# A change to a kernel

A Trainium2 kernel in raw Bass. Each change is traced through the code before it is run; then its result is given, and at the end why.

## The inputs

From the reference program:

~~~python
D_MODEL = 1024
BATCH = 1
SEQ = 512
DEPTH = 2
N_MIXERS = 2
N_LRU_LAYERS = (DEPTH + 1) // 2
N_FOX_LAYERS = DEPTH // 2
EPS = 1e-6
LRU_WIDTH = 1536
LRU_BLOCKS = 12
LRU_BLOCK_W = LRU_WIDTH // LRU_BLOCKS
CONV_WIDTH = 4
LRU_C = 8.0
FOX_HEADS = 16
FOX_HEAD_DIM = 64
FOX_WIDTH = FOX_HEADS * FOX_HEAD_DIM
Q_BLOCK = 128
NEG_INF = -1e30
D_CONV = D_MODEL
CONV_WIDTH_2 = 3
RET_HEADS = 4
RET_QK_DIM = 128
RET_V_DIM = 256
RET_QK = RET_HEADS * RET_QK_DIM
RET_V = RET_HEADS * RET_V_DIM
CHUNK = 128
ROPE_BASE = 10000.0
D_FF = 4 * D_MODEL
MAX_START = 1024
IN_SIZES = (D_CONV, D_CONV, D_CONV, RET_QK, RET_QK, RET_V, RET_V, D_MODEL, D_MODEL)
D_IN = 3 * D_CONV + 2 * RET_QK + 2 * RET_V + 2 * D_MODEL
_drawn_inputs = setup_inputs
def setup_inputs(seed=0):
    out = dict(first_inputs(seed))
    for name, value in second_inputs(seed + 1).items():
        if name != "x":
            out[name + "_2"] = value
    return out
def setup_inputs(seed=0):
    import zlib
    import numpy as np
    out = dict(_drawn_inputs(seed))
    spreads = {}
    factors = {'lru_ba': 8.0,
     'lru_bx': 8.0,
     'ret_norm_2': 7.135,
     'norm_final_2': 8.05,
     'norm_mlp_2': 3.457}
    for name, (base, spread) in spreads.items():
        noise = np.random.default_rng([zlib.crc32(name.encode()), seed]).standard_normal(out[name].shape)
        drawn = base * np.exp(spread * noise) if base else spread * noise
        out[name] = __import__('jax').numpy.asarray(drawn.astype(out[name].dtype))
    for name, factor in factors.items():
        out[name] = (out[name] * factor).astype(out[name].dtype)
    return out
~~~

## The kernel

This version passes the check below. Parts that the changes do not touch are left out, as marked.

~~~python
import math
from contextlib import ExitStack
import numpy as np
import concourse.bass as bass
from concourse import mybir
from concourse.alu_op_type import AluOpType as ALU
F32 = mybir.dt.float32
F32R = mybir.dt.float32r
BF16 = mybir.dt.bfloat16
I32 = mybir.dt.int32
ACT = mybir.ActivationFunctionType
AX_X = mybir.AxisListType.X
# ... lines 13 to 15 left out
DT = D // P
TT = SEQ // P
# ... lines 18 to 39 left out
V_NG = 0
V_FG = V_NG + 2 * DT
# ... lines 42 to 68 left out
    def __init__(self, kind, chunks=0, turns=0, incs=None, **args):
        self.kind, self.chunks, self.turns, self.args = kind, chunks, turns, args
        self.incs = incs or {}
class Loop:
    def __init__(self, name, count, body):
        self.name, self.count, self.body = name, count, body
SPLIT = {"a_hi": 4, "a_lo": 4}
INCS = {
    "prep": {}, "rates": {}, "enter": {},
    "norm": {"a_hi": DT // 2, "a_lo": DT // 2, "act_out": DT // 2, "vec": DT // 2},
    "x": {},
    "taps": {"act_out": 4},
    "conv": {"vec": 12, **SPLIT},
    "gates": {},
    "input_gate": {"act_out": 5, "vec": 4},
    "scan": {"vec": 3},
    "lru_gate": {"act_out": 4},
    "gate_mul": {"vec": 4, **SPLIT},
    "residual": {},
    "forget": {"act_out": 1, "vec": 22 + TT},
    "fq": {"act_out": 4, "vec": 4}, "fk": {"act_out": 4, "vec": 4}, "v": {},
    "first_head": {}, "attention": {}, "last_head": {},
    "fox_gate": {"act_out": 4, "vec": 4, **SPLIT},
    "squares": {"act_out": DT // 2, "vec": DT // 2},
    "renorm": {"act_out": DT + DT // 2 + 1, "vec": 2 * DT + DT // 2 + 1, "a_hi": DT, "a_lo": DT},
    "trig": {"act_out": 2, "vec": 19},
    "qk": {"act_out": 8, "vec": 10},
    "ret_scores": {},
    "ret_out": {"act_out": 1, "vec": TT + 7},
    "ret_turn": SPLIT,
    "g": {"act_out": 4},
    "gb": {"act_out": 4},
# ... lines 101 to 104 left out
    "ga": {"act_out": 4},
    "merge": {"vec": 4, **SPLIT},
    "up": {"vec": 4, **SPLIT},
    "final": {"act_out": 1, "vec": 1},
}
STATS = {"stats": 1, "sumsq_read": 1, "vec": 1 + TT}
def schedule():
    def s(kind, chunks=0, turns=0, stats=False, **args):
        incs = dict(INCS[kind])
        if stats:
            for k, v in STATS.items():
                incs[k] = incs.get(k, 0) + v
        return Step(kind, chunks, turns, incs, stats=stats, **args)
    def norm(gain):
        return [s("norm", gain=gain, part=0), s("norm", gain=gain, part=1)]
    def open_and_close(kind, *between, chunks=4, stats=False, **args):
        n = chunks // 2
        opening = s(kind, n, 0, part="open", **args)
        opening.incs = {}
        return [opening, *between, s(kind, n, 1, stats, part="close", **args)]
    def last_product(chunks, k, gain, **args):
        first, second = norm(gain)
        return [s("residual", chunks, 1, k=k, j=0, **args), first,
                s("residual", chunks, 1, k=k, j=1, **args), second]
    def gates(n):
        at = {"b": n // 2, "half": n % 2}
# ... lines 131 to 145 stand in the diff
                            *open_and_close("fox_gate", s("last_head"))]),
           s("residual", 4, 1, k="y", j=0), s("squares"), s("trig"),
           s("residual", 4, 1, k="y", j=1), s("renorm")]
    layer = [s("enter"),
             Loop("half", 2, [s("qk", 4, 1, True), s("v", 4, 1, to="ret"),
                              s("ret_scores", 0, 1, hh=0), s("ret_scores", 0, 1, hh=1),
                              s("ret_out", 0, 1, hh=0), s("ret_out", 0, 1, hh=1),
                              s("g", 4, 1), s("ret_turn", 0, 1)]),
             Loop("half", 2, [s("gb", 4, 1), s("ret_proj", 4, 1)]),
             Loop("half", 2, [s("cc", 4, 1), s("cu", 4, 1), s("cb", 4, 1), s("ga", 4, 1)]),
             s("merge", 4, 1, j=0), s("merge", 4, 1, j=1), *last_product(4, "m", "mlp"),
             Loop("quarter", 4, [s("up", 4, 1, True, j=0), s("up", 4, 1, j=1),
                                 s("residual", 4, 1, k="y", j=0), s("residual", 4, 1, k="y", j=1)]),
             *norm("next")]
    return lru + fox + [Loop("layer", LAYERS, layer), s("final")]
COUNTED = ("turn", "chunk", "used", "a_hi", "a_lo", "act_out", "vec", "stats", "sumsq_read", "halves")
def step_delta(step):
    out = {k: step.incs.get(k, 0) for k in COUNTED}
    out["turn"], out["chunk"] = step.turns, step.chunks
    out["used"] = step.chunks if step.args.get("part") == "open" else max(step.chunks - 1, 0)
    out["halves"] = step.kind == "last_head"
    return out
def delta(item):
    if isinstance(item, Step):
        return step_delta(item)
    total = {k: 0 for k in COUNTED}
# ... lines 172 to 174 left out
    return {k: v * item.count for k, v in total.items()}
class Tally:
# ... lines 177 to 181 left out
    def value(self, name, plus=0, times=1):
        out = times * self.fixed[name] + plus
        for _, var, per in self.loops:
            if per[name]:
                out = var * (times * per[name]) + out
        return out
    def var(self, name):
        return next(v for n, v, _ in reversed(self.loops) if n == name)
    def walk(self, eng, items, emit):
        for item in items:
# ... lines 192 to 199 left out
            assert per["chunk"] % RING == 0 and per["turn"] % 2 == 0
            before = dict(self.fixed)
            with eng.Fori(0, item.count) as i:
# ... lines 203 to 205 left out
            self.fixed = {k: before[k] + item.count * per[k] for k in COUNTED}
def build(nc, stream, xT, vecs, consts, positions, outT, cum_dram):
# ... lines 208 to 211 left out
    with ctx:
# ... lines 213 to 224 left out
        arena = sb("arena", [P, A_WORDS], F32)
# ... lines 226 to 278 left out
        def ft(n):
            return area(6144 + SEQ * n, SEQ)[0:HEADS, :]
# ... lines 281 to 299 left out
        evacuated = sem("evacuated")
        a_hi = sem("a_hi")
        a_lo = sem("a_lo")
        act_out = sem("act_out")
        vec = sem("vec")
# ... lines 305 to 324 left out
        def wait(eng, s, value):
            if not isinstance(value, int) or value > 0:
                eng.wait_ge(s, value)
# ... lines 328 to 367 left out
        def _(pe):
            T = Tally()
            def begin_turn(plus=0):
                wait(pe, evacuated, T.value("turn", 4 * (plus - 1), 4))
                if T.fresh_stats:
                    pe.wait_ge(sumsq_read, T.value("stats"))
                    T.fresh_stats = False
                return 4 * ((T.fixed["turn"] + plus) % 2)
            def product(step, tile, ready=None, tokens_out=False):
                part = step.args.get("part")
                set_ = 4 * (T.fixed["turn"] % 2) if part == "close" else begin_turn()
                k_at = KT * step.chunks if part == "close" else 0
                for c in range(step.chunks):
                    slot = (T.fixed["chunk"] + c) % RING
                    if step.args["stats"] and c == step.chunks - 1:
# ... lines 383 to 409 left out
            def statistics(set_):
                pe.wait_ge(vec, T.mark["sumsq"])
                wait(pe, evacuated, T.value("turn", 0, 4))
# ... lines 413 to 434 left out
            def conv(step):
                T.mark["xc", step.args["b"]] = T.value("a_lo", 4)
            def gate_mul(step):
# ... lines 438 to 452 left out
            def of_y(step):
                first = step.args.get("j", 0) == 0
                n_k = KT * step.chunks
                lru = step.args.get("k") == "lru"
                def slot(k):
                    if lru:
                        return 4 * step.args["b"] + k
                    return (8 + k if k < 4 else k - 4) if step.args.get("k") == "m" else k
                def ready(k):
                    if lru:
# ... lines 463 to 468 left out
                product(step, lambda k: (y_hi[:, slot(k), :], y_lo[:, slot(k), :]),
                        ready if step.kind == "residual" else all_ready)
# ... lines 471 to 483 left out
            def attention(step):
                half = T.var("half")
                def heads(count, plus=0):
                    return T.value("halves", plus, count * HEADS // 2)
# ... lines 488 to 495 left out
                        pe.matmul(out, q_hi[rows, pair, q_cols], k_hi[rows, pair, 0:n], start=True, stop=False)
                        pe.matmul(out, q_hi[rows, pair, q_cols], k_lo[rows, pair, 0:n], start=False, stop=False)
                        pe.matmul(out, q_lo[rows, pair, q_cols], k_hi[rows, pair, 0:n], start=False, stop=False)
                        pe.matmul(out, ones_b[0:3, :], cum_rows[0:3, half * (HEADS // 2) + hh, 0:n],
                                  start=False, stop=False)
                        pe.matmul(bank[t][:, t * P:n], ident_b[:, :], mask_b[:, :], start=False, stop=True)\
                            .then_inc(scores_ready, 1)
                def turn(hh):
                    pe.wait_ge(probs_ready, heads(5, 5 * hh + 5))
                    if hh:
                        pe.wait_ge(turned_act, heads(2, 2 * hh))
                        pe.wait_ge(turned_vec, heads(1, hh))
                    for j in range(TT):
                        for t in range(j, TT):
                            at = P * t * (t + 1) // 2 + P * j
                            mm = pe.transpose(turned_bank(j)[:, (t - j) * P:(t - j) * P + P],
                                              probs[:, hh % 2, at:at + P], ident[:, :])
                        if j != 2:
                            mm.then_inc(turned, 1)
                def values(hh):
                    rows = slice(HD * (hh % 2), HD * (hh % 2) + HD)
                    pe.wait_ge(turned_act, heads(2, 2 * hh + 2))
                    pe.wait_ge(turned_vec, heads(1, hh + 1))
                    if hh:
                        pe.wait_ge(o_copied, heads(1, hh))
                    for j in range(TT):
                        at, n = tri(j)
# ... lines 523 to 530 stand in the diff
                if step.kind == "attention":
                    for hh in range(HEADS // 2):
                        if hh + 1 < HEADS // 2:
# ... lines 534 to 539 stand in the diff
            def ret_scores(step):
                hh = step.args["hh"]
                set_ = begin_turn()
                if hh == 0:
                    pe.wait_ge(vec, T.value("vec"))
                for j in range(TT):
                    n = SEQ - P * j
                    pe.matmul(bank[set_ + j][:, 0:n], qk[:, 2 + hh, P * j:P * j + P], qk[:, hh, P * j:SEQ],
                              start=True, stop=True).then_inc(bank_ready, 1)
            def ret_out(step):
                hh = step.args["hh"]
                set_ = begin_turn()
                pe.wait_ge(evacuated, T.value("turn", -4, 4))
                for t in range(TT):
                    for j in range(t + 1):
                        at = tri(j)[0] + (t - j) * P
                        mm = pe.matmul(bank[set_ + t][:, 0:RV], st[:, hh, at:at + P],
                                       rv[:, j, hh * RV:hh * RV + RV], start=j == 0, stop=j == t)
                    mm.then_inc(bank_ready, 1)
            def ret_turn(step):
                set_ = begin_turn()
                pe.wait_ge(evacuated, T.value("turn", -4, 4))
                for n in range(4):
                    hh, f = n // 2, n % 2
                    for t in range(TT):
                        mm = pe.transpose(bank[set_ + n][:, t * P:t * P + P],
                                          st[:, hh, t * RV + f * P:t * RV + f * P + P], ident[:, :])
                    mm.then_inc(bank_ready, 1)
            def whole_norm(step):
                pe.wait_ge(vec, T.value("vec", DT // 2 if step.kind == "renorm" else 0))
                pe.wait_ge(evacuated, T.value("turn", 0, 4))
                pe.matmul(bank[4 * (T.fixed["turn"] % 2)][:, :], ones[:, :], sumsq[:, :], start=True, stop=True)\
# ... lines 572 to 577 left out
            kinds = {"prep": prep, "norm": norm, "x": of_h, "gates": gates, "lru_gate": of_h,
                     "residual": of_y, "forget": forget, "fq": of_h, "fk": of_h, "v": of_h,
                     "first_head": attention, "attention": attention, "last_head": attention,
                     "fox_gate": fox_gate, "renorm": whole_norm, "trig": nothing,
                     "rates": nothing, "enter": enter, "gate_mul": gate_mul, "conv": conv,
                     "taps": nothing, "input_gate": nothing, "scan": nothing, "squares": nothing,
                     "qk": of_h, "ret_scores": ret_scores, "ret_out": ret_out, "ret_turn": ret_turn,
                     "g": of_h, "gb": of_h, "ret_proj": of_y, "cc": of_h, "cu": of_h, "cb": of_h,
                     "ga": of_h, "merge": of_y, "up": of_h, "final": whole_norm}
            T.walk(pe, steps, lambda step: kinds[step.kind](step))
        def split_slots(T, step):
            for n in range(AHEAD, AHEAD + step.chunks):
                yield n, (T.fixed["chunk"] + n) % RING
        @block.scalar
        def _(act):
            T = Tally()
            A = nc.scalar
            part_before = [None]
            def split_ahead(step):
                opened = part_before[0] == "open"
                if step.chunks:
                    part_before[0] = step.args.get("part")
                for n, slot in split_slots(T, step):
                    if n == RING - 1 and not opened:
                        wait(act, bank_ready, T.value("turn", 0, 4))
                    else:
                        act.wait_ge(chunk_used, T.value("used", n - RING + 1))
                    loaded = 16 * ((T.fixed["chunk"] + n) // RING + 1)
                    for _, var, per in T.loops:
                        loaded = var * (16 * per["chunk"] // RING) + loaded
# ... lines 608 to 616 stand in the diff
                act.wait_ge(stats_ready, T.value("stats", 1))
                set_ = 4 * (T.fixed["turn"] % 2)
                if step.kind != "forget":
                    set_ = 4 - set_
                A.activation(rms[:, :], bank[set_ + 3][:, :], ACT.Sqrt, scale=1.0 / D,
                             bias=eps_t[:, 0:1]).then_inc(sumsq_read, 1)
            def hi(n, src, slot):
                A.activation(y_hi[:, slot, :], src, ACT.Copy).then_inc(a_hi, 1)
            def prep(step):
                for k in range(DT):
                    act.dma_start(x[:, k, :], xT[k * P:(k + 1) * P, :]).then_inc(x_in[k], 16)
                act.wait_ge(inputs_in, 64)
                act.wait_ge(consts_ready, CONSTS)
                act.wait_ge(raw_loaded[0], 16)
                A.activation(w_hi[:, 0, :], w_raw[:, 0, :], ACT.Copy).then_inc(hi_ready, 1)
            def rates(step):
                act.wait_ge(rates_v, 1)
                A.activation(small[:, 0:LT], small[:, 0:LT], ACT.Exp, scale=-1.0).then_inc(rates_a, 1)
            def gain_column(step, k):
                g = step.args["gain"]
                if isinstance(g, int):
                    return vec_t[:, g + k:g + k + 1]
                base = V_LAYER + {"next": L_COLS + L_MIX, "mlp": L_MLP}[g] + k
                return vec_t[:, bass.ds(T.var("layer") * L_COLS + base, 1)]
            def norm(step):
                first = T.fixed["turn"] == 0
                if step.args["part"] == 1 and not isinstance(step.args["gain"], int):
                    for i in range(DT // 2):
                        square(DT // 2 + i, i)
                    for i in range(DT // 2):
                        k = DT // 2 + i
                        A.activation(h_hi[:, k, :], x[:, k, :], ACT.Copy, scale=gain_column(step, k))\
                            .then_inc(a_hi, 1)
                    return
                for i in range(DT // 2):
                    k = step.args["part"] * DT // 2 + i
                    if first:
                        act.wait_ge(x_in[k], 16)
                    A.activation(h_hi[:, k, :], x[:, k, :], ACT.Copy, scale=gain_column(step, k))\
                        .then_inc(a_hi, 1)
                    square(k, i)
                    if first and k < AHEAD - 1:
                        act.wait_ge(raw_loaded[k + 1], 16)
                        A.activation(w_hi[:, k + 1, :], w_raw[:, k + 1, :], ACT.Copy).then_inc(hi_ready, 1)
            def square(k, i, before=0):
                if i >= 2:
                    act.wait_ge(vec, T.value("vec", before + i - 1))
                A.activation(xsq[:, i % 2, :], x[:, k, :], ACT.Square).then_inc(act_out, 1)
            def taps(step):
                b = step.args["b"]
# ... lines 667 to 672 stand in the diff
                b = step.args["b"]
                for n in range(4):
                    act.wait_ge(vec, T.value("vec", 8 + n + 1))
                    hi(n, xc[:, 4 * b + n, :], xc_slot(b, n))
            def gates(step):
                first = 4 * step.args["b"] + 2 * step.args["half"]
                set_ = 4 * (T.fixed["turn"] % 2)
                for q in range(2):
                    for n, (to, bias) in enumerate(((g_r, V_BA), (g_i, V_BX))):
                        banks(2 * q + n)
                        A.activation(to[:, q, :], bank[set_ + 2 * q + n][:, :], ACT.Sigmoid,
                                     bias=vec_t[:, bias + first + q:bias + first + q + 1]).then_inc(evacuated, 1)
            def input_gate(step):
                first = 4 * step.args["b"] + 2 * step.args["half"]
                if first == 0:
                    act.wait_ge(rates_v, RATES_V)
                for to, scale, func in ((g_t, rate, ACT.Tanh), (g_d, rate_m2, ACT.Exp)):
                    for q in range(2):
                        A.activation(to[:, q, :], g_r[:, q, :], func, scale=scale[:, first + q:first + q + 1])\
                            .then_inc(act_out, 1)
                act.wait_ge(vec, T.value("vec", 2))
                A.activation(g_t, g_t, ACT.Sqrt, scale=-1.0).then_inc(act_out, 1)
            def in_place(tile, func):
                for n in range(4):
                    act.wait_ge(evacuated, T.value("turn", n + 1, 4))
                    A.activation(tile(n), tile(n), func).then_inc(act_out, 1)
# ... lines 699 to 705 left out
            def gate_mul(step):
                b = step.args["b"]
                split_vec(lambda n: gate_t(b, n), lambda n: 4 * b + n, lambda n: n + 1)
            def hi_parts(raw, part):
                for n in range(4):
                    act.wait_ge(evacuated, T.value("turn", n + 1, 4))
                    A.activation(part[:, n, :], raw[:, n, :], ACT.Copy).then_inc(act_out, 1)
# ... lines 713 to 716 left out
            def forget(step):
                act.wait_ge(vec, T.value("vec", 1 + TT + 2))
                A.activation(quarter(1), quarter(1), ACT.Exp, scale=-1.0).then_inc(act_out, 1)
            def attention(step):
                def heads(count, plus=0):
                    return T.value("halves", plus, count * HEADS // 2)
# ... lines 723 to 747 left out
            def take_root():
                A.activation(rms[:, :], bank[4 * (T.fixed["turn"] % 2)][:, :], ACT.Sqrt, scale=1.0 / D,
                             bias=eps_t[:, 0:1]).then_inc(act_out, 1)
# ... lines 751 to 753 left out
            def renorm(step):
# ... lines 755 to 759 left out
                for k in range(DT):
# ... lines 761 to 763 left out
                    A.activation(xsq[:, k % 2, :], x[:, k, :], ACT.Square).then_inc(act_out, 1)
# ... lines 765 to 767 left out
            def trig(step):
                act.wait_ge(vec, T.value("vec", 10))
                A.activation(sin_t, area(1024, SEQ), ACT.Sin, scale=pcol[:, 1:2]).then_inc(act_out, 1)
                act.wait_ge(vec, T.value("vec", 19))
                A.activation(cos_t, area(1536, SEQ), ACT.Sin).then_inc(act_out, 1)
            def qk_step(step):
                vb = 1 + TT
                set_ = 4 * (T.fixed["turn"] % 2)
                for n in range(4):
# ... lines 777 to 779 left out
                    for a, b in ((0, RQK // 2), (RQK // 2, 0)):
                        A.activation(swap[a:a + RQK // 2, n % 2, :], bank[set_ + n][b:b + RQK // 2, :],
                                     ACT.Copy).then_inc(act_out, 1)
            def ret_out(step):
                act.wait_ge(vec, T.value("vec", TT + 6))
                A.activation(small[:, 72:76], small[:, 64:68], ACT.Sqrt, scale=1.0 / RV, bias=eps_t[:, 0:1])\
                    .then_inc(act_out, 1)
            def ret_turn(step):
                half = T.var("half")
                for n in range(4):
                    act.wait_ge(evacuated, T.value("turn", n + 1, 4))
# ... lines 791 to 806 left out
            def up(step):
                vb = 1 + TT if step.args["stats"] else 0
                split_vec(lambda n: up_t[:, n, :], lambda n: 4 * step.args["j"] + n, lambda n: vb + n + 1)
            def x_step(step):
                pass
            kinds = {"prep": prep, "norm": norm, "x": x_step, "gates": gates, "lru_gate": lru_gate,
                     "taps": taps, "conv": conv, "input_gate": input_gate, "squares": squares,
                     "forget": forget, "first_head": attention, "attention": attention,
                     "fox_gate": fox_gate, "fq": lambda step: hi_parts(fq, q_hi), "fk": lambda step: hi_parts(fk, k_hi),
                     "renorm": renorm, "trig": trig, "qk": qk_step, "ret_out": ret_out,
                     "rates": rates, "gate_mul": gate_mul,
                     "ret_turn": ret_turn, "g": g_step, "gb": gb_step, "ga": ga_step, "cb": cb_step,
                     "merge": merge, "up": up, "final": final}
            def emit(step):
                split_ahead(step)
                if step.kind in kinds and step.args.get("part") != "open":
                    join(step)
                    if step.args["stats"]:
                        statistics(step)
                    kinds[step.kind](step)
            T.walk(act, steps, emit)
        @block.vector
        def _(dve):
            T = Tally()
            V = nc.vector
            def split_ahead(step):
                for n, slot in split_slots(T, step):
                    dve.wait_ge(hi_ready, T.value("chunk", n + 1))
# ... lines 835 to 843 stand in the diff
                dve.wait_ge(vec, T.value("vec", n))
            def read(n):
                dve.wait_ge(evacuated, T.value("turn", n + 1, 4))
            def acted(n):
                dve.wait_ge(act_out, T.value("act_out", n))
            def the_bank(n):
                return bank[4 * (T.fixed["turn"] % 2) + n]
            def evacuate(tile):
                for n in range(4):
                    banks(n)
                    V.tensor_tensor(tile(n), the_bank(n)[:, :], rms[:, :], ALU.mult).then_inc(evacuated, 1)
            def split_lo(tile, slot):
                for n in range(4):
                    dve.wait_ge(a_hi, T.value("a_hi", n + 1))
                    V.tensor_tensor(y_lo[:, slot(n), :], tile(n), y_hi[:, slot(n), :].bitcast(F32),
                                    ALU.subtract).then_inc(a_lo, 1)
            def statistics():
                dve.wait_ge(sumsq_read, T.value("stats", 1))
                V.reciprocal(rms[:, :], rms[:, :]).then_inc(vec, 1)
                for t in range(TT):
                    got(1 + t)
                    V.tensor_tensor_reduce(junk[:, :], rms[:, t * P:t * P + P], ident[:, :], 1.0, 0.0,
                                           ALU.mult, ALU.add, rms_col[:, t:t + 1]).then_inc(vec, 1)
                got(1 + TT)
            def prep(step):
                V.memset(ones_b[:, :], 1.0).then_inc(consts_ready, 1)
# ... lines 870 to 881 left out
            def rates(step):
                count = [0]
                def link(ins):
                    count[0] += 1
                    ins.then_inc(rates_v, 1)
                    dve.wait_ge(rates_v, count[0])
                a = vec_t[:, V_AP:V_AP + LT]
                c0, c1, c2, c3 = (small[:, LT * n:LT * n + LT] for n in range(4))
                link(V.scalar_tensor_tensor(out=c0, in0=a, scalar=-1.0, in1=a, op0=ALU.mult, op1=ALU.max))
                dve.wait_ge(rates_a, 1)
                link(V.tensor_scalar(c1, c0, 2.0, None, ALU.add))
                link(V.reciprocal(c1, c1))
                link(V.tensor_tensor(c0, c0, c1, ALU.mult))
                link(V.tensor_tensor(c1, c0, c0, ALU.mult))
                link(V.tensor_scalar(c2, c1, ATANH[0], None, ALU.mult))
                for c in ATANH[1:] + [1.0]:
                    link(V.scalar_tensor_tensor(out=c2, in0=c2, scalar=c, in1=c1 if c < 1 else c0,
                                                op0=ALU.add, op1=ALU.mult))
                link(V.tensor_scalar(c3, a, -1.0, 0.0, ALU.mult, ALU.max))
                link(V.scalar_tensor_tensor(out=c3, in0=c2, scalar=2.0, in1=c3, op0=ALU.mult, op1=ALU.add))
                link(V.tensor_scalar(rate[:, :], c3, LRU_C / 2, None, ALU.mult))
                link(V.tensor_scalar(rate_m2[:, :], c3, -LRU_C, None, ALU.mult))
                assert count[0] == RATES_V, count
# ... lines 905 to 914 left out
                                       op1=ALU.subtract).then_inc(a_lo, 1)
            def add_square(k, square, last):
                acted(square)
                if k == 0:
                    V.tensor_copy(sumsq[:, :], xsq[:, 0, :]).then_inc(vec, 1)
                else:
                    got(last)
                    V.tensor_tensor(sumsq[:, :], sumsq[:, :], xsq[:, k % 2, :], ALU.add)\
                        .then_inc(vec, 1)
            def norm(step):
                first = T.fixed["turn"] == 0
                if step.args["part"] == 1 and not isinstance(step.args["gain"], int):
                    for i in range(DT // 2):
                        add_square(DT // 2 + i, i + 1, i)
                    for i in range(DT // 2):
                        lo_of_h(DT // 2 + i, i, gain_column(step, DT // 2 + i))
                    return
                for i in range(DT // 2):
                    k = step.args["part"] * DT // 2 + i
                    lo_of_h(k, i, gain_column(step, k))
                    add_square(k, i + 1, i)
                    if first and k < AHEAD - 1:
                        first_lo(k + 1)
            def x_step(step):
                evacuate(lambda n: u_pad[:, n, CONV1 - 1:])
            def conv(step):
# ... lines 941 to 947 stand in the diff
                        V.scalar_tensor_tensor(out=xc[:, 4 * b + n, :], in0=u_pad[:, n, at:at + SEQ],
                                               scalar=vec_t[:, col:col + 1], in1=xc[:, 4 * b + n, :],
                                               op0=ALU.mult, op1=ALU.add).then_inc(vec, 1)
                split_lo(lambda n: xc[:, 4 * b + n, :], lambda n: xc_slot(b, n))
            def input_gate(step):
                blk = 4 * step.args["b"] + 2 * step.args["half"]
                acted(4)
                V.scalar_tensor_tensor(out=g_d, in0=g_d, scalar=1.0, in1=g_t, op0=ALU.add,
                                       op1=ALU.mult).then_inc(vec, 1)
                got(1)
                V.scalar_tensor_tensor(out=g_t, in0=g_d, scalar=2.0, in1=g_d, op0=ALU.subtract,
                                       op1=ALU.mult).then_inc(vec, 1)
                V.tensor_tensor(g_i, g_i, xc[:, blk:blk + 2, :], ALU.mult).then_inc(vec, 1)
                got(2)
                V.tensor_scalar(g_d, g_d, -1.0, 1.0, ALU.mult, ALU.add).then_inc(vec, 1)
            def scan(step):
                blk = 4 * step.args["b"] + 2 * step.args["half"]
                V.tensor_tensor(g_i, g_i, g_t, ALU.mult).then_inc(vec, 1)
                got(1)
                for q in range(2):
                    V.tensor_tensor_scan(xc[:, blk + q, :], g_d[:, q, :], g_i[:, q, :], 0.0,
                                         ALU.mult, ALU.add).then_inc(vec, 1)
            def times_and_split(tile, other, slot):
                for n in range(4):
                    V.tensor_tensor(tile(n), tile(n), other(n), ALU.mult).then_inc(vec, 1)
                split_lo(tile, slot)
            def lru_gate(step):
                evacuate(lambda n: gate_t(step.args["b"], n))
            def gate_mul(step):
                b = step.args["b"]
                times_and_split(lambda n: gate_t(b, n), lambda n: xc[:, 4 * b + n, :], lambda n: 4 * b + n)
            def residual(step):
                j = step.args["j"]
                for n in range(4):
                    banks(n)
                    V.tensor_tensor(x[:, 4 * j + n, :], the_bank(n)[:, :], x[:, 4 * j + n, :], ALU.add)\
                        .then_inc(evacuated, 1)
            def forget(step):
                count = [1 + TT]
                def link(ins):
                    count[0] += 1
                    ins.then_inc(vec, 1)
                    got(count[0])
                banks(3)
                for g in range(TT):
                    rows, cols = slice(32 * g, 32 * g + 32), slice(P * g, P * g + P)
                    V.tensor_tensor(quarter(0)[rows, :], the_bank(0)[rows, cols], rms[rows, cols], ALU.mult)\
                        .then_inc(evacuated, 1)
                read(3)
# ... lines 997 to 1002 stand in the diff
                link(V.tensor_tensor(f1, f1, f2, ALU.mult))
                link(V.tensor_tensor(f2, f1, f1, ALU.mult))
                link(V.tensor_scalar(f3, f2, ATANH[0], None, ALU.mult))
                for c in ATANH[1:] + [1.0]:
                    link(V.scalar_tensor_tensor(out=f3, in0=f3, scalar=c, in1=f2 if c < 1 else f1,
                                                op0=ALU.add, op1=ALU.mult))
                link(V.tensor_scalar(f0, f0, 0.0, None, ALU.min))
                link(V.scalar_tensor_tensor(out=f1, in0=f3, scalar=-2.0, in1=f0, op0=ALU.mult, op1=ALU.add))
# ... lines 1011 to 1017 stand in the diff
                link(V.tensor_copy(cum_part(1), ft(0)))
                link(V.tensor_tensor(ft(0), ft(0), cum_part(1), ALU.subtract))
                link(V.tensor_copy(cum_part(2), ft(0)))
                assert count[0] == step.incs["vec"], count
            def fq_step(step):
                for n in range(4):
                    banks(n)
                    V.scalar_tensor_tensor(out=fq[:, n, :], in0=the_bank(n)[:, :], scalar=-HD ** -0.5,
                                           in1=rms[:, :], op0=ALU.mult, op1=ALU.mult).then_inc(evacuated, 1)
                lo_parts(fq, q_hi, q_lo)
            def fk_step(step):
                evacuate(lambda n: fk[:, n, :])
                lo_parts(fk, k_hi, k_lo)
            def lo_parts(raw, part_hi, part_lo):
                for n in range(4):
                    acted(n + 1)
                    V.tensor_tensor(part_lo[:, n, :], raw[:, n, :], part_hi[:, n, :].bitcast(F32),
                                    ALU.subtract).then_inc(vec, 1)
            def v_step(step):
                to = v_tok if step.args["to"] == "fox" else rv
                for t in range(TT):
                    banks(t)
                    V.tensor_scalar(to[:, t, :], the_bank(t)[:, :], rms_col[:, t:t + 1], None, ALU.mult)\
                        .then_inc(evacuated, 1)
            def attention(step):
                def heads(count, plus=0):
                    return T.value("halves", plus, count * HEADS // 2)
# ... lines 1045 to 1088 left out
            def fox_gate(step):
                half = T.var("half")
                evacuate(lambda n: fox_t[:, n, :])
                acted(4)
                times_and_split(lambda n: fox_t[:, n, :], lambda n: fq[:, n, :], lambda n: half * 4 + n)
            def renorm(step):
# ... lines 1095 to 1097 left out
                acted(half + 1)
                V.reciprocal(rms[:, :], rms[:, :]).then_inc(vec, 1)
                got(half + 1)
# ... lines 1101 to 1112 left out
            def final(step):
                acted(1)
                V.reciprocal(rms[:, :], rms[:, :]).then_inc(vec, 1)
                got(1)
# ... lines 1117 to 1119 left out
            def trig(step):
                count = [0]
                def link(ins):
                    count[0] += 1
                    ins.then_inc(vec, 1)
                    got(count[0])
                angle, k_t, r_s, r_c = (area(SEQ * n, SEQ) for n in range(4))
                dve.wait_ge(decay_in, 32)
                link(V.tensor_copy(cos_t, sin_t.bitcast(I32)))
                link(V.tensor_scalar(angle, cos_t, pcol[:, 0:1], None, ALU.mult))
                def reduce(out, quarter):
                    link(V.tensor_scalar(k_t, angle, 1 / (2 * math.pi), quarter, ALU.mult, ALU.add))
                    link(V.tensor_scalar(k_t, k_t, MAGIC, None, ALU.add))
                    link(V.tensor_scalar(k_t, k_t, MAGIC, None, ALU.subtract))
                    for n, part in enumerate(two_pi_parts()):
                        link(V.scalar_tensor_tensor(out=out, in0=k_t, scalar=-part, in1=out if n else angle,
# ... lines 1136 to 1138 left out
                link(V.tensor_scalar(r_s, r_s, top, -top, ALU.min, ALU.max))
                reduce(r_c, 0.25)
                link(V.tensor_scalar(r_c, r_c, math.pi / 2, top, ALU.add, ALU.min))
                link(V.tensor_scalar(r_c, r_c, -top, None, ALU.max))
                assert count[0] == 19, count
            def qk_step(step):
# ... lines 1145 to 1147 left out
                got(vb + 2)
                for n in range(4):
                    acted(2 * n + 2)
                    V.tensor_tensor(swap[:, n % 2, :], swap[:, n % 2, :], sin_r, ALU.mult).then_inc(vec, 1)
                    V.tensor_tensor(qk[:, n, :], the_bank(n)[:, :], cos_r, ALU.mult).then_inc(evacuated, 1)
                    got(vb + 2 + 2 * n + 1)
                    read(n)
                    V.tensor_tensor(qk[:, n, :], qk[:, n, :], swap[:, n % 2, :], ALU.add).then_inc(vec, 1)
            def ret_scores(step):
                hh = step.args["hh"]
                half = T.var("half")
                for j in range(TT):
                    at, n = tri(j)
                    banks(j)
                    V.scalar_tensor_tensor(out=st[:, hh, at:at + n], in0=the_bank(j)[:, 0:n],
                                           scalar=RQK ** -0.5, in1=decay[:, half * 2 + hh, 0:n],
                                           op0=ALU.mult, op1=ALU.mult).then_inc(evacuated, 1)
            def ret_out(step):
# ... lines 1166 to 1171 left out
                got(TT)
# ... lines 1173 to 1175 left out
                got(TT + 1)
                V.scalar_tensor_tensor(out=diff, in0=diff, scalar=RV / 4, in1=diff, op0=ALU.mult,
                                       op1=ALU.mult).then_inc(vec, 1)
                got(TT + 2)
                V.tensor_scalar(mean, mean, 0.5, None, ALU.mult).then_inc(vec, 1)
                got(TT + 4)
                V.tensor_tensor(var, var, diff, ALU.add).then_inc(vec, 1)
                acted(1)
                V.reciprocal(small[:, 76:80], small[:, 72:76]).then_inc(vec, 1)
                got(TT + 7)
                for t in range(TT):
                    V.tensor_scalar(st[:, hh, t * RV:t * RV + RV], the_bank(t)[:, 0:RV],
                                    small[:, 60 + t:61 + t], small[:, 76 + t:77 + t],
                                    ALU.subtract, ALU.mult).then_inc(evacuated, 1)
            def layer_column(at):
                return vec_t[:, bass.ds(T.var("layer") * L_COLS + at, 1)]
            def ret_turn(step):
                half = T.var("half")
                for n in range(4):
                    banks(n)
                    col = vec_t[:, bass.ds(T.var("layer") * L_COLS + (half * 4 + (V_LAYER + L_RN + n)), 1)]
                    V.scalar_tensor_tensor(out=sg[:, n, :], in0=the_bank(n)[:, :], scalar=col, in1=sg[:, n, :],
                                           op0=ALU.mult, op1=ALU.mult).then_inc(evacuated, 1)
# ... lines 1199 to 1207 left out
            def ret_proj(step):
                half = T.var("half")
                for n in range(4):
                    banks(n)
                    m = m_t[:, half * 4 + n, :]
                    V.tensor_tensor(m, the_bank(n)[:, :], m, ALU.mult).then_inc(evacuated, 1)
# ... lines 1214 to 1216 left out
            def cu_step(step):
                for n in range(4):
                    banks(n)
                    if n >= 2:
                        got(n - 1)
                    V.tensor_tensor(tmp2[:, n % 2, :], the_bank(n)[:, :], rms[:, :], ALU.mult).then_inc(evacuated, 1)
# ... lines 1223 to 1225 left out
            def cb_step(step):
                half = T.var("half")
                for pair in range(2):
# ... lines 1229 to 1231 left out
                    for tap in range(CONV2):
                        for q in range(2):
                            n = 2 * pair + q
                            col = vec_t[:, bass.ds(T.var("layer") * L_COLS + (
                                half * 4 + (V_LAYER + L_CW + (CONV2 - 1 - tap) * DT + n)), 1)]
                            z = z_pad[:, n, CONV2 - 1 - tap:CONV2 - 1 - tap + SEQ]
                            if tap == 0:
                                V.tensor_scalar(tmp2[:, q, :], z, col, None, ALU.mult).then_inc(vec, 1)
                            else:
                                got(vb + 2 * tap - 2 + q + 1)
                                V.scalar_tensor_tensor(out=tmp2[:, q, :], in0=z, scalar=col, in1=tmp2[:, q, :],
                                                       op0=ALU.mult, op1=ALU.add).then_inc(vec, 1)
                    for q in range(2):
                        n = 2 * pair + q
                        banks(n)
                        got(vb + 4 + q + 1)
                        V.tensor_tensor(tmp2[:, q, :], the_bank(n)[:, :], tmp2[:, q, :], ALU.mult)\
                            .then_inc(evacuated, 1)
# ... lines 1250 to 1257 left out
            def merge(step):
                j = step.args["j"]
                for n in range(4):
                    banks(n)
                    g = ga_t[:, 4 * j + n, :]
                    V.tensor_tensor(g, the_bank(n)[:, :], g, ALU.mult).then_inc(evacuated, 1)
# ... lines 1264 to 1275 left out
            kinds = {"prep": prep, "norm": norm, "x": x_step, "lru_gate": lru_gate,
                     "residual": residual, "forget": forget, "fq": fq_step,
# ... lines 1278 to 1280 left out
                     "rates": rates, "gate_mul": gate_mul, "conv": conv, "input_gate": input_gate,
# ... lines 1282 to 1285 left out
            def emit(step):
                split_ahead(step)
                if step.kind not in kinds or step.args.get("part") == "open":
                    return
                join(step)
                if step.args["stats"]:
# ... lines 1292 to 1294 left out
def order_of_weights(lru_w_in, lru_wa, lru_wx, lru_w_out, fox_w_in, fox_w_out, w_in, w_conv_out,
# ... lines 1296 to 1301 left out
    for kind, args in flat_order():
        b = args.get("b", 0)
        half = args.get("half", 0)
        layer = args.get("layer", 0)
        j = args.get("j", 0)
        rows = {"open": slice(0, D // 2), "close": slice(D // 2, D)}.get(args.get("part"))
# ... lines 1308 to 1316 left out
        elif kind == "residual" and args["k"] == "lru":
            out.append(group(lru_w_out, [(512 * j, 512)], rows or slice(512 * b, 512 * b + 512)))
        elif kind == "residual" and "layer" not in args:
            out.append(group(fox_w_out, [(512 * j, 512)]))
        elif kind == "residual" and args["k"] == "m":
            out.append(group(w_o[layer], [(512 * j, 512)]))
        elif kind == "residual":
# ... lines 1324 to 1330 left out
        elif kind in ("fq", "fk", "fox_gate") or (kind == "v" and "layer" not in args):
# ... lines 1332 to 1335 left out
        elif kind in ("v", "g", "gb", "cc", "cu", "cb", "ga"):
# ... lines 1337 to 1346 left out
def flat_order():
    def walk(items, env):
        for item in items:
            if isinstance(item, Loop):
                for i in range(item.count):
# ... lines 1352 to 1395 left out
    args = [nc.dram_tensor(f"in_{k}", v.shape, mybir.dt.from_np(v.dtype), kind="ExternalInput").ap()
            for k, v in arrays.items()]
# ... lines 1398 to 1402 left out
~~~

## The check

Each version is built for the chip and then run in the instruction-level simulator with its race detector on. The run must end, and the outputs must be finite and agree with the reference within bounds. A version can fail by a data race, a semaphore race, a deadlock, NaN or inf, wrong values, a read of memory that it has not written, or a refusal by the build. The simulator fills memory that was never written with NaN and refuses most reads of bytes that still belong to an earlier tile.

## Change 1, to the kernel above

~~~diff
--- before.py
+++ after.py
@@ -131,15 +131,15 @@
         return s("gates", 1, 1, **at), s("input_gate", **at), s("scan", **at)
     g = [gates(n) for n in range(6)]
     lru = [s("prep"), *norm(V_NG),
-           *open_and_close("x", s("rates"), stats=True, b=0), s("taps", b=0), s("conv", b=0),
-           *open_and_close("x", b=1), s("taps", b=1), g[0][0], s("conv", b=1, beside=True),
+           *open_and_close("x", s("rates"), stats=True, b=0), s("taps", b=0),
+           *open_and_close("x", s("conv", b=0), b=1), s("taps", b=1), g[0][0], s("conv", b=1, beside=True),
            *open_and_close("x", g[0][1], b=2), g[0][2], s("taps", b=2), g[1][0], s("conv", b=2, beside=True),
            *open_and_close("lru_gate", g[1][1], b=0), g[1][2], g[2][0], s("gate_mul", b=0, beside=True),
            *open_and_close("lru_gate", g[2][1], b=1), g[2][2], g[3][0],
            *open_and_close("lru_gate", g[3][1], b=2), g[3][2], g[4][0], s("gate_mul", b=1, beside=True),
            *open_and_close("residual", g[4][1], k="lru", b=0, j=0), g[4][2], g[5][0],
-           *open_and_close("residual", g[5][1], k="lru", b=0, j=1), g[5][2],
-           s("gate_mul", b=2), *last_product(2, "lru", V_NG + DT, b=2)]
+           *open_and_close("residual", g[5][1], g[5][2], s("gate_mul", b=2), k="lru", b=0, j=1),
+           *last_product(2, "lru", V_NG + DT, b=2)]
     fox = [s("forget", 1, 1, True),
            Loop("half", 2, [s("fq", 4, 1), s("fk", 4, 1),
                             *open_and_close("v", s("first_head"), to="fox"), s("attention"),
@@ -523,8 +523,8 @@
                         mm = pe.matmul(bank[7][rows, P * j:SEQ], v_tok[:, j, hh * HD:hh * HD + HD],
                                        probs_t[:, at:at + n], start=j == 0, stop=j == TT - 1)
                     mm.then_inc(o_ready, 1)
-                pe.wait_ge(evacuated, T.value("turn", 0, 4))
                 if step.kind == "first_head":
+                    pe.wait_ge(evacuated, T.value("turn", 0, 4))
                     pe.wait_ge(vec, T.value("vec"))
                     pe.wait_ge(cum_in, 16)
                     scores(0)
@@ -534,6 +534,8 @@
                             scores(hh + 1)
                         if hh:
                             values(hh - 1)
+                        else:
+                            pe.wait_ge(evacuated, T.value("turn", 0, 4))
                         turn(hh)
                 if step.kind == "last_head":
                     values(HEADS // 2 - 1)
@@ -608,9 +610,10 @@
                     act.wait_ge(raw_loaded[slot], loaded)
                     A.activation(w_hi[:, slot, :], w_raw[:, slot, :], ACT.Copy).then_inc(hi_ready, 1)
             def join(step):
-                wait(act, evacuated, T.value("turn", -4 if step.args.get("beside") else 0, 4))
+                late = step.args.get("beside") or step.kind == "taps"
+                wait(act, evacuated, T.value("turn", -4 if late else 0, 4))
                 for s, name in ((vec, "vec"), (a_lo, "a_lo"), (act_out, "act_out"), (a_hi, "a_hi")):
-                    wait(act, s, T.value(name))
+                    wait(act, s, T.value(name, -4 if step.kind == "conv" and name == "act_out" else 0))
             def banks(n, plus=0):
                 act.wait_ge(bank_ready, T.value("turn", 4 * plus + n + 1, 4))
             def statistics(step):
@@ -667,6 +670,7 @@
                 for n in range(4):
                     col = V_CW + (CONV1 - 1) * LT + 4 * b + n
                     bias = V_CBIAS + 4 * b + n
+                    act.wait_ge(evacuated, T.value("turn", n + 1 - 4, 4))
                     A.activation(xc[:, 4 * b + n, :], u_pad[:, n, CONV1 - 1:], ACT.Identity,
                                  scale=vec_t[:, col:col + 1], bias=vec_t[:, bias:bias + 1]).then_inc(act_out, 1)
             def conv(step):
@@ -835,9 +839,10 @@
                     V.tensor_tensor(w_lo[:, slot, :], w_raw[:, slot, :], w_hi[:, slot, :].bitcast(F32),
                                     ALU.subtract).then_inc(lo_ready, 1)
             def join(step):
-                wait(dve, evacuated, T.value("turn", -4 if step.args.get("beside") else 0, 4))
+                late = step.args.get("beside") or step.kind == "taps"
+                wait(dve, evacuated, T.value("turn", -4 if late else 0, 4))
                 for s, name in ((vec, "vec"), (a_lo, "a_lo"), (act_out, "act_out"), (a_hi, "a_hi")):
-                    wait(dve, s, T.value(name))
+                    wait(dve, s, T.value(name, -4 if step.kind == "conv" and name == "act_out" else 0))
             def banks(n, plus=0):
                 dve.wait_ge(bank_ready, T.value("turn", 4 * plus + n + 1, 4))
             def got(n):
@@ -941,7 +946,9 @@
                 b = step.args["b"]
                 for tap in range(1, CONV1):
                     for n in range(4):
-                        if tap > 1:
+                        if tap == 1:
+                            acted(n + 1 - 4)
+                        else:
                             got(4 * (tap - 2) + n + 1)
                         col = V_CW + (CONV1 - 1 - tap) * LT + 4 * b + n
                         at = CONV1 - 1 - tap
@@ -997,6 +1004,7 @@
                 f0, f1, f2, f3 = (quarter(n) for n in range(4))
                 link(V.tensor_scalar(f0, f0, vec_t[:, V_BF:V_BF + 1], None, ALU.add))
                 link(V.scalar_tensor_tensor(out=f1, in0=f0, scalar=-1.0, in1=f0, op0=ALU.mult, op1=ALU.max))
+                link(V.memset(ft(2), 1.0))
                 acted(1)
                 link(V.tensor_scalar(f2, f1, 2.0, None, ALU.add))
                 link(V.reciprocal(f2, f2))
@@ -1011,7 +1019,6 @@
                 for g in range(TT):
                     V.tensor_copy(ft(1)[:, P * g:P * g + P], f1[32 * g:32 * g + HEADS, :]).then_inc(vec, 1)
                 count[0] += TT
-                link(V.memset(ft(2), 1.0))
                 link(V.tensor_tensor_scan(ft(0), ft(2), ft(1), 0.0, ALU.mult, ALU.add))
                 link(V.tensor_copy(cum_part(0), ft(0)))
                 link(V.tensor_tensor(ft(0), ft(0), cum_part(0), ALU.subtract))
~~~

### Trace

1. The diff, hunk by hunk.
 - Schedule: `conv` b=0 moves between the open and close of `x` b=1; `g[5][2]` and `gate_mul` b=2 move between the open and close of `residual` j=1.
 - PE attention: the `evacuated` wait moves into `first_head`, and, for the attention step, in front of `turn(0)`.
 - Act `join`: `taps` waits for `evacuated` one turn earlier; `conv` waits for `act_out` less 4.
 - Act `taps`: a wait per n on `evacuated`, before reading `u_pad[:, n]`.
 - DVE `join`: the same two loosenings.
 - DVE `conv`: tap 1 gains `acted(n + 1 - 4)`.
 - DVE `forget`: `link(V.memset(ft(2), 1.0))` moves from after the four `ft(1)` copies to after the f1 abs.

2. Do the tallies hold for moved `conv` b=0? An opening has `incs = {}` and 0 turns, so at `conv` the turn is 1, as after `x` b=0. Join asks `evacuated` >= 4, all of `x` b=0. `act_out` less 4 is the value before the taps, since the opening adds none. Tap 1 with n=0 asks for base+1, n=3 for base+4 of the four `taps` activations, so each in-place read of `xc[:, n, :]` follows its writer. PE sets `T.mark["xc", 0]` at the same place in its walk, before `g[0][0]`. The close of `x` b=1 then overwrites `u_pad`: its join waits for `vec` (all 12 conv instructions) and `act_out` (all taps), which closes both write-after-read pairs.

3. Is `taps` early against its producer? For b=0, turn=1: n=0 waits for 4-3=1, n=3 for 4; the join value is 0 and is skipped. `evacuate` increments once per n on DVE, in order, and taps read from column `CONV1 - 1`, exactly the bytes it writes. For b=1, turn=2: 5, 6, 7, 8. Could Act's own `gates` increments meet these? `g[0][0]` follows `taps` on Act, so its increments come after the wait for 8. For b=2 the `gates` turn lies before `x` b=2, whose DVE join waits for it in full. No other increment meets the counts.

4. `conv` b=1, `beside`: `gates` adds one turn and no `act_out`. The join at turn less 4 covers `x` b=1, and less 4 in `act_out` still lands just before the taps. Act's `hi` waits for `vec` 8+n+1, the last tap for n. These hold.

5. Does `gate_mul` b=2 collide with the open residual? That residual reads slots `4 * step.args["b"] + k` for k 0 to 7, b=0: slots 0 to 7. `gate_mul` b=2 writes 8 to 11. If `gates` 5 still read one of these for its xc operand, the non-beside join waits for `evacuated` through that turn, and its Act evacuation follows the matmuls. `scan` g[5][2] stands ahead, and the join's `vec` covers it. The PE lines of `ready` for lru are partly left out; the values they would use come from the walked order. No wait in `gate_mul` depends on the close, so no cycle appears.

6. Attention: what did the removed wait protect? `first_head` keeps its wait. In `attention`, hh=0, `scores(1)` now precedes the wait. It writes `bank[t]`, t 0 to 3. `values` uses `bank[7]`, and `turned_bank` shares the high banks by appearance (definition left out). With the v product open while `first_head` writes banks 0 to 3, v must occupy 4 to 7. So v's evacuation reads other banks than `scores(1)` writes. `turn(0)` is behind the new else branch, and `values(0)`, the first reader of `v_tok`, comes at hh=1, after it. `last_head` asks for nothing new, as v's turn was already awaited. The reuse wait for banks 0 to 3 inside `scores` is in left-out lines; no printed line faults it.

7. `forget`: counts. `link` raises `count`, increments `vec` and calls `got(count[0])`, so it waits after the instruction it issues. With count starting at 1+TT=5: f0 add is 6, f1 abs 7, memset 8. Act waits for `vec` at 1+TT+2 = 7, the f1 abs; its Exp on `quarter(1)` is right. The memset touches `ft(2)`; whether that area meets a `quarter` is in left-out lines. The total is unchanged, so the assert stands.

8. What waits left with the moved line? Before, the order was: four `V.tensor_copy(ft(1)[:, P * g:P * g + P], ...)` with bare `.then_inc(vec, 1)`, `count[0] += TT`, then `link(memset)`, whose `got` waited for a count past all four copies. Then came the scan. Now the order is: copies g=0 to 3, `count[0] += TT` (Python only), then at once `link(V.tensor_tensor_scan(ft(0), ft(2), ft(1), 0.0, ...))`. Its `got` stands after the scan.

9. Does another line order the copies before the scan? The last `got` before it belongs to the f1 link ahead of the copies, and covers only that count. Nothing printed between the copies and the scan waits on `vec`. All of them are on DVE, and the scan reads `ft(1)` columns 0 to 511 on partitions 0 to HEADS-1, the bytes the copies write, 384 to 511 by the copy issued immediately before.

10. Is DVE queue order enough? The Trainium skill's VectorE page says the drain does not make a same-engine read-after-write safe: a `tensor_copy` of the tail a previous op wrote saw stale columns, and a semaphore is needed. An intervening instruction could at best help the first three copies, not g=3. The kernel agrees in habit: each chained DVE dependence elsewhere in `forget` passes through `got`. So the scan's read of `ft(1)` against the copies is unordered. The detector needs only the missing order, whatever values result.

11. Weighing: the tap, conv, gate and attention waits close by count. The scan in `forget` reads `ft(1)` with no wait behind its four copies, on every schedule, since the `got` carrying that order left with the memset. No deadlock or build refusal follows from the printed lines. The forecast is a data race on `ft(1)` between the last copies and the scan.

Verdict before the run: it fails with a data race (chance of passing: 4 in 100).

### Result

The version failed with a data race.

~~~text
RaceCondition: Single-core race (core 0)
READ(arena) without proper synchronization with prior op WRITE(arena) which is DVE instruction #293, but this READ is only synchronized with DVE instructions through #292.
Prior Instruction I-8056 : DVE TensorCopy wait:S[vec]>=132 out=[dt.float32@arena_set+6656:[[14348, 16], [1, 128]]] in=[dt.float32@arena_set+7808:[[14348, 16], [1, 128]]]  update:S[vec]++1
Current Instruction I-8060 : DVE TensorScalarPtr out=[dt.float32@arena_set+6144:[[14348, 16], [1, 512]]] in=[dt.float32@arena_set+7168:[[14348, 16], [1, 512]], 0, dt.float32@arena_set+6656:[[14348, 16], [1, 512]]] op0=AluOpType.mult reverse0=False op1=AluOpType.add reverse1=False apply_transpose=False is_tensor_scalar_addr=False is_scalar_tensor_tensor=True is_tensor_tensor_scan=True negate_second_output=False  update:S[vec]++1
~~~

## Trying a fix

Steps 8 to 10 found this fault: the scan I-8060 reads `ft(1)` at 6656, 512 wide, while I-8056, DVE #293, writes its first 128 columns; DVE is ordered only through #292. The repair tried supplies a `vec` wait covering all four copies, directly behind `count[0] += TT`, leaving the memset early.

~~~diff
--- before.py
+++ after.py
@@ -1020,4 +1020,5 @@
                     V.tensor_copy(ft(1)[:, P * g:P * g + P], f1[32 * g:32 * g + HEADS, :]).then_inc(vec, 1)
                 count[0] += TT
+                got(count[0])
                 link(V.tensor_tensor_scan(ft(0), ft(2), ft(1), 0.0, ALU.mult, ALU.add))
                 link(V.tensor_copy(cum_part(0), ft(0)))
~~~

The wait asks for exactly the increments already issued on DVE, including all four copies, so the scan is ordered and no deadlock arises. It adds no increment, so the closing assert and the tallies stand. The remaining risk is a fault that this stop hid, most likely in `attention`, where `scores(1)` now precedes the `evacuated` wait and its bank-reuse waits are left out. The counts and banks in print speak for a pass. Chance of passing: 88 in 100.

The patched version passed the check.

The run confirms that the fault is gone and that no second one stood behind it, though the patched version was not run on a chip. `got(count[0])` cures the fault: it supplies the missing order and no more than the read needs. The memset stays early, so no part of the change is given up. That `attention` might hide a fault was a guess at left-out lines, and the pass found none there. No other printed place needs the same mend.

## Why change 1 failed

The deciding rule is in the Trainium skill's VectorE page: queue order alone does not make a same-engine read-after-write safe. Before the change, the `got(count[0])` inside `link(V.memset(ft(2), 1.0))` protected the scan, since it waited past all four copies.

Harm on a chip is unclear and not run. The page measured stale tails, but also that one intervening DVE op removes the staleness. Three copies stand between the reported pair; the g=3 copy has none, yet the scan reaches its columns only after 384 others. The page's model of held instructions also speaks against harm: the g=3 copy reads from partition 96 and the scan from partition 0, and a Vector instruction whose first SBUF input starts in another quadrant than that of the last one to read SBUF starts only when every earlier Vector instruction has finished.

The trace in hindsight. The forecast was right, and by the real cause. Steps 8 to 10 decided it. The counts 6, 7 and 8 in step 7 recount correctly, as does Act's wait at 7.

Two smaller slips changed nothing. Step 2 says that PE sets `T.mark["xc", 0]` at the same place in its walk, but `conv` b=0 now comes after the opening of `x` b=1; the mark's value is the same, since an opening adds no `a_lo`. Step 10 says that each chained DVE dependence elsewhere in `forget` passes through `got`, but the one from the four evacuations to the f0 add passes through `read(3)`, a wait on `evacuated`.

Step 11 names the last copies, while the message pairs the scan with the first, g=0; all four are unordered.

Step 6 rested on left-out lines and inference ("by appearance", "must occupy"); step 5 also left part of `ready` unseen. The patched version keeps those edits and passes, so they meet no checker fault there. Step 7's doubt about `ft(2)` is settled for f1 by the message: `ft(2)` spans 7168 to 7679, and f1 starts at 7808. For the other quarters, whose definition is left out, only the patched version answers: it keeps the memset in its new place.

To carry over. When an instruction whose helper also waits is moved away from unwaited producers on the same Vector queue, check which later read relied on that wait. A count advanced in Python orders nothing until a wait uses it.
